# A change to a kernel

A Trainium2 kernel in raw Bass. Each change is traced through the code before it is run; then its result is given, and at the end why.

## The inputs

From the reference program:

~~~python
D_MODEL = 1024
BATCH = 1
SEQ = 512
DEPTH = 2
CHUNK = 64
Q_BLOCK = 128
HEAD_DIM = 64
N_HEADS_DIFF = 4
DIFF_V_DIM = 2 * HEAD_DIM
N_HEADS_SB = 8
N_HEADS_FOX = 8
W_DIFF = N_HEADS_DIFF * DIFF_V_DIM
W_SB = N_HEADS_SB * HEAD_DIM
W_FOX = N_HEADS_FOX * HEAD_DIM
D_MIX = W_DIFF + W_SB + W_FOX
ROT_DIM = HEAD_DIM // 4
ROPE_THETA = 500000.0
NORM_EPS = 1e-6
IN_SPLITS = [W_DIFF, W_DIFF, W_DIFF, W_DIFF,
             W_SB, W_SB, W_SB, W_SB,
             W_FOX, W_FOX, W_FOX, W_FOX,
             N_HEADS_FOX]
D_IN = sum(IN_SPLITS)
DEPTH_2 = 1
D_RNN = 1024
N_LRU_BLOCKS = 16
LRU_BLOCK = D_RNN // N_LRU_BLOCKS
CONV_WIDTH = 4
LRU_C = 8.0
ATTN_GROUPS = ((128, 1), (512, 4), (2048, 16))
N_GROUPS = len(ATTN_GROUPS)
HEADS_PER_GROUP = 4
HEAD_DIM_2 = 128
ATTN_WIDTH = N_GROUPS * HEADS_PER_GROUP * HEAD_DIM_2
ATTN_OUT_WIDTH = HEADS_PER_GROUP * HEAD_DIM_2
ROPE_DIM = HEAD_DIM_2 // 4
N_BRANCHES = 2
D_FF = ((8 * D_MODEL // 3 + 255) // 256) * 256
EPS = 1e-6
def setup_inputs(seed=0):
    out = dict(first_inputs(seed))
    for name, value in second_inputs(seed + 1).items():
        if name != "x":
            out[name + "_2"] = value
    return out
def setup_inputs(seed=0):
    import zlib
    import numpy as np
    out = dict(_drawn_inputs(seed))
    spreads = {}
    factors = {'diff_subln': 2.907,
     'pre_mix_norm_2': 3.445,
     'b_rg_2': 38.574,
     'b_ig_2': 27.355,
     'post_mix_norm_2': 5.13,
     'pre_ffn_norm_2': 12.353,
     'post_ffn_norm_2': 55.121,
     'conv_b_2': 4.478}
    for name, (base, spread) in spreads.items():
        noise = np.random.default_rng([zlib.crc32(name.encode()), seed]).standard_normal(out[name].shape)
        drawn = base * np.exp(spread * noise) if base else spread * noise
        out[name] = __import__('jax').numpy.asarray(drawn.astype(out[name].dtype))
    for name, factor in factors.items():
        out[name] = (out[name] * factor).astype(out[name].dtype)
    return out
~~~

## The kernel

This version passes the check below. Parts that the changes do not touch are left out, as marked.

~~~python
import math
import numpy as np
import concourse.bass as bass
from concourse import mybir
S, D, P = 512, 1024, 128
TT, DC = S // P, D // P
DEPTH, HD = 2, 64
KINDS = ("diff", "sb", "fox")
ROT1, ROT2 = 16, 32
H2, G2 = 4, 3
D_FF = 2816
FC = D_FF // P
# ... lines 13 to 15 left out
COLS = 512
# ... lines 17 to 23 left out
def plan():
    groups, steps, blocks = [], [], []
    def dense(tag, rows, orient, **more):
        g = dict(tag=tag, n=rows // BC, orient=orient, index=len(groups), first=len(blocks), **more)
# ... lines 28 to 32 left out
        out.append(("drain", len(groups) - 1))
# ... lines 34 to 49 left out
    def tile_by_tile(dense_steps):
        *rest, one, two, drain = dense_steps
        return rest + [blk[:4] + ((j,),) for j in range(4) for blk in (one, two)] + [drain]
    def attention(l, kind):
        return [("att", l, kind, n, part) for n in range(ATT_STEPS[kind]) for part in range(2)]
    def project(tag, l, ki, m=0):
        turn = KINDS[ki] == "diff" and tag == "qk"
        out = dense(tag, DC, "tok" if turn or tag == "v" else "feat", l=l, kind=KINDS[ki], ki=ki, m=m)
        return out + ([("rope", len(groups) - 1)] if turn else [])
    def output(l, ki):
        return [st for m in range(2) for st in dense("o", 4, "tok", l=l, kind=KINDS[ki], ki=ki, m=m)]
    for l in range(DEPTH):
# ... lines 62 to 67 left out
        for ki, kind in enumerate(KINDS):
# ... lines 69 to 75 left out
            else:
                parts = [(project("qk", l, 2, 1), 15), (project("g", l, 2), done)]
                *ahead, block, drain = output(l, 1)
                left = [block, drain]
# ... lines 80 to 88 left out
    steps += dense("xr", DC, "feat", m=0)
    lru = [("lru", part, c) for part in ("decide", "decay", "scale", "scan") for c in range(DC)]
    parts = [(dense("xr", DC, "feat", m=1), DC // 2), (dense("gr", DC, "feat", m=0, which=0), DC),
             (dense("gr", DC, "feat", m=1, which=0), 2 * DC), (dense("gate", DC, "feat", m=0, which=0), 3 * DC + 3),
             (dense("gate", DC, "feat", m=1, which=0), 3 * DC + 6)]
    first_mix = dense("mix", DC, "feat", m=0, which=0)
    steps += weave(parts + [(first_mix[:2], len(lru))], lru) + first_mix[2:]
    steps += dense("mix", DC, "feat", m=1, which=0)
    steps.append(("angles",))
    for g in range(G2):
        for tag in ("q2", "k2"):
            steps += dense(tag, DC, "tok", g=g)
            steps += [("rope", len(groups) - 1)]
        steps += dense("v2", DC, "tok", g=g)
    steps += attention(2, "dil")
    for m in range(2):
        steps += dense("gate", DC, "feat", m=m, which=1)
    for m in range(2):
        steps += dense("mix", 4, "feat", m=m, which=1)
        steps.append(("mixsplit", m))
    steps += dense("o2", DC, "tok", m=0) + tile_by_tile(dense("o2", DC, "tok", m=1))
    steps.append(("post", 2))
    steps.append(("norm", 3))
    for m in range(FC // 2):
        steps += dense("ffn", DC, "feat", m=m)
    steps += dense("down", FC, "tok", m=0) + tile_by_tile(dense("down", FC, "tok", m=1))
    steps.append(("post", 3))
    late, pending = [], None
    for st in steps:
# ... lines 118 to 123 left out
        elif pending is not None and st[0] == "block" and st[4][-1] == 3:
# ... lines 125 to 127 left out
    used, full, use = [0] * 8, [0] * 8, {}
    maps = 0
    def take(key, bank, signal=True):
        use[key] = (bank, used[bank], full[bank] + 1 if signal else None)
        used[bank] += 1
        full[bank] += 1 if signal else 0
# ... lines 134 to 137 left out
    for st in steps:
        if st[0] == "drain":
            g = groups[st[1]]
            for j in range(4):
                take(("dense", st[1], j), j, signal=j < 3)
# ... lines 143 to 159 left out
        elif st[0] == "att":
# ... lines 161 to 194 left out
            if kind == "fox" and factors_at(n, part) is not None:
# ... lines 196 to 225 left out
def build(nc, x, wstream, w_ff, f_bias, lam_vec, subln, gains, post_gains, masks, ident_in, sel_in, rope1, positions,
# ... lines 227 to 230 left out
    def at(name, shape, dt, offset=None):
        size = int(np.prod(shape[1:])) * mybir.dt.size(dt)
        if offset is None:
            offset = cursor[0]
            cursor[0] += (size + 63) // 64 * 64
        return nc.alloc_sbuf_tensor_at(name, list(shape), dt, offset=offset)
    x_res = at("x_res", [P, TT, D], f32)
    vhl = at("vhl", [P, TT, 8, 2, HD], f32r, cursor[0] - TT * D * 4)
    mix = x_res[:, :, :].rearrange("p t (a s) -> p (t a) s", s=S)
    act_at = cursor[0]
    act_hl = at("act_hl", [P, DC, 2, S], f32r)
    y_ffn = at("y_ffn", [P, TT, D], f32, act_at)
# ... lines 243 to 246 left out
    probs = at("probs", [P, 10, S], f32)
    pt_hl = at("pt_hl", [P, 2, TT + 1, S], f32r, probs_at + 4 * S * 4)
    tok_tmp = probs[:, 0:4, :]
    sig = probs[:, 0:8, :]
    ff_in, ff_log = probs[0:8, 4, :], probs[0:8, 5, :]
    probs_t = probs[:, 6:9, :]
# ... lines 253 to 259 left out
    y_acc = at("y_acc", [P, TT, D], f32)
# ... lines 261 to 292 left out
    g_post = at("g_post", [P, D], f32)
# ... lines 294 to 305 left out
    wg = probs[:, 0:4, :].rearrange("p a (b n) -> p (a b) n", n=P)
    bg = at("bg", [P, 2, DC], f32)
    lam8 = at("lam8", [P, 3, DC], f32)
    stat = at("stat", [P, 64], f32)
# ... lines 310 to 315 left out
    bank = [nc.alloc_psum_tensor(f"bank{i}", [P, S], f32) for i in range(8)]
# ... lines 317 to 320 left out
    s_first = nc.alloc_semaphore("first")
    s_dve_step = nc.alloc_semaphore("dve_step")
    s_act_step = nc.alloc_semaphore("act_step")
# ... lines 324 to 338 left out
    s_x_new = nc.alloc_semaphore("x_new")
    s_h_scale = nc.alloc_semaphore("h_scale")
# ... lines 341 to 355 left out
    s_am_done = nc.alloc_semaphore("am_done")
    s_mult_done = nc.alloc_semaphore("mult_done")
    s_lru_val = nc.alloc_semaphore("lru_val")
    s_lru_high = nc.alloc_semaphore("lru_high")
    s_lru_low = nc.alloc_semaphore("lru_low")
    s_lam_log = nc.alloc_semaphore("lam_log")
    s_lam8_ready = nc.alloc_semaphore("lam8_ready")
    s_ang_ready = nc.alloc_semaphore("ang_ready")
    s_sin_done = nc.alloc_semaphore("sin_done")
    s_mix_high = nc.alloc_semaphore("mix_high")
    s_mix_low = nc.alloc_semaphore("mix_low")
    s_hid_val = nc.alloc_semaphore("hid_val")
    s_hid_high = nc.alloc_semaphore("hid_high")
    s_hid_low = nc.alloc_semaphore("hid_low")
# ... lines 370 to 375 stand in the diff
    bank_free = [nc.alloc_semaphore(f"bank_free{i}") for i in range(8)]
    def full(key):
        return bank_full[USE[key][0]], USE[key][2]
    def drained(key):
        return bank_free[USE[key][0]], USE[key][1] + 1
    def earlier(key):
        return bank_free[USE[key][0]], USE[key][1]
    def tile_full(g, j):
        if j < 3:
            return full(("dense", g, j))
        return s_block_used, GROUPS[g]["first"] + GROUPS[g]["n"]
    def bank_of(key):
        return bank[USE[key][0]]
    def freed(key):
        return bank_free[USE[key][0]]
# ... lines 391 to 394 left out
    def group_drained(g):
        return [drained(("dense", g["index"], j)) for j in range(4)]
    def group_turned(g):
        return [drained(("rope", g["index"], j)) for j in range(4)]
    def geometry(kind, a, i):
        first = max(i - 1, 0) if kind == "dil" and a == 0 else 0
        return first, i + 1 - first
# ... lines 402 to 418 left out
        both = vhl[:, j].rearrange("p (q a) h d -> p q (a h) d", a=2)
# ... lines 420 to 434 left out
    LAST = [group("o", l=l, ki=len(KINDS) - 1, m=1)["index"] for l in range(DEPTH)]
    LAST += [group("o2", m=1)["index"], group("down", m=1)["index"]]
    AFTER_NORM = {("qk", 0, 0, 0): 0, ("qk", 1, 0, 0): 1, ("xr", 0, 0, 0): 2, ("ffn", 0, 0, 0): 3}
    def values_before(gi):
        n = 0
        for st in STEPS:
            if st == ("drain", gi):
# ... lines 442 to 455 left out
    def o_end(l, kind):
# ... lines 457 to 459 left out
        return g["first"] + g["n"]
# ... lines 461 to 481 left out
    def whole(t):
        return t if isinstance(t, bass.AP) else t[tuple(slice(None) for _ in t.shape)]
    with nc.Block() as block:
        @block.sync
        def _(sp):
            for t in range(TT):
                sp.dma_start(x_res[:, t, :], x.rearrange("b (t p) d -> p (b t) d", p=P)[:, t, :]).then_inc(x_in[t], 16)
                if t == 0:
                    for dst, src in FIRST:
                        sp.dma_start(whole(dst), whole(src)).then_inc(s_first, 16)
            for b in range(RING):
                if b == 2:
                    for dst, src in CONSTS:
                        sp.dma_start(whole(dst), whole(src)).then_inc(s_consts, 16)
                sp.dma_start(w_raw[:, b, :], wstream[b]).then_inc(loaded[b], 16)
            def q_twice(g):
                for j in (0, 2):
                    p = 2 * g["m"] + j // 2
                    sp.wait_ge(s_qk_high, MARKS["qk_high", (g["index"], j)])
                    for a in range(2):
                        own, other = slice(a * HD, (a + 1) * HD), slice((1 - a) * HD, (2 - a) * HD)
                        sp.dma_start(q_dup[other, p, a, :].bitcast(f32), q_dup[own, p, a, :].bitcast(f32))\
                            .then_inc(s_q_twice[g["m"]], 16)
            twice = {g["first"] + g["n"] - 1 + (1 if g["kind"] == "diff" else 0): g for g in GROUPS if g["tag"] == "qk"}
            for b in range(RING, NB):
                sp.wait_ge(s_block_used, b - RING + 1)
                sp.dma_start(w_raw[:, b % RING, :], wstream[b]).then_inc(loaded[b % RING], 16)
# ... lines 509 to 517 stand in the diff
                pool.wait_ge(s_high_done, b + 1)
                nc.gpsimd.tensor_tensor(
                    w_hl[:, slot, 1].rearrange("p c n -> p (c n)"), w_raw[:, slot, :],
                    w_hl[:, slot, 0].rearrange("p c n -> p (c n)").bitcast(f32),
                    ALU.subtract).then_inc(s_low_done, 1)
            with pool.Fori(0, NB // RING) as turn:
                for slot in range(RING):
                    low(turn * RING + slot, slot)
            for b in range(NB // RING * RING, NB):
                low(b, b % RING)
        @block.tensor
        def _(pe):
            def three(out_ap, hi, lo, feat, start, stop):
                (wh, wl), (ah, al) = hi, lo
                if feat:
# ... lines 533 to 538 left out
            def product(b, gi, k, tiles):
                g = GROUPS[gi]
                A, w = operand(g), w_hl[:, b % RING]
                if tiles[0] == 0:
# ... lines 543 to 545 left out
                    if g["tag"] == "mix":
                        if g["which"] == 0:
                            pe.wait_ge(s_lru_low, last)
                        else:
                            pe.wait_ge(*drained(("Y", 2, "dil", last - 1)))
# ... lines 551 to 554 left out
                if tiles[0] == 0 and (g["tag"], g.get("l", 0), g.get("ki", 0), g.get("m", 0)) in AFTER_NORM:
                    for c in range(k * BC, (k + 1) * BC):
                        pe.wait_ge(*drained(("norm", AFTER_NORM[g["tag"], g.get("l", 0), g.get("ki", 0), g.get("m", 0)], c)))
                if tiles[0] == 0:
                    pe.wait_ge(s_low_done, b + 1)
                for j in tiles:
                    if k == 0:
                        if earlier(("dense", gi, j))[1] > 0:
                            pe.wait_ge(*earlier(("dense", gi, j)))
                    js = slice(j * P, (j + 1) * P)
                    for cc in range(BC):
                        c, feat = k * BC + cc, g["orient"] == "feat"
                        ws, as_ = (js, slice(None)) if feat else (slice(None), js)
                        mm = three(bank[j][:, :], (w[:, 0, cc, ws], w[:, 1, cc, ws]),
                                   (A[:, c, 0, as_], A[:, c, 1, as_]), feat,
                                   start=(c == 0), stop=(c == g["n"] * BC - 1))
                    if k == g["n"] - 1 and j < 3:
                        mm.then_inc(filled(("dense", gi, j)), 1)
                if tiles[-1] == 3:
                    mm.then_inc(s_block_used, 1)
            def keep_busy(done, n):
                pe.wait_ge(*drained(done))
                for _ in range(n):
                    pe.matmul(bank[0][:, :], mask_b[:, len(MASKS), :], mask_b[:, 0:4, :].rearrange("p a n -> p (a n)"),
                              start=True, stop=True)
            def norm_turn(i, part):
                if i > 0 and part == 0:
                    keep_busy(("dense", LAST[i - 1], 0), 10)
# ... lines 583 to 585 left out
                for t in range(TT):
                    if part == 0 and i > 0 and t > 0:
                        keep_busy(("dense", LAST[i - 1], 0), 5)
                    if part == 0:
                        pe.wait_ge(s_h_rows, i * TT + t + 1)
                    for c in NORM_CHUNKS[part]:
                        tr = pe.matmul(bank_of(("norm", i, c))[:, t * P:(t + 1) * P], x_res[:, t, c * P:(c + 1) * P],
# ... lines 593 to 595 left out
                if i > 0 and part == 0:
                    keep_busy(("dense", LAST[i - 1], 0), 4)
# ... lines 598 to 618 left out
            def scores(l, kind, n):
                p, i = n // 4, row_tile(kind, n)
                for a in unit_maps(kind):
                    first, nb = geometry(kind, a, i)
# ... lines 623 to 625 left out
                    rows, keys = slice(i * P, (i + 1) * P), slice(first * P, (first + nb) * P)
# ... lines 627 to 634 left out
                    masked = [kb for kb in range(first, first + nb) if mask_of(kind, a, i, kb)]
                    for kb in masked:
                        cols = slice((kb - first) * P, (kb - first + 1) * P)
                        mm = pe.matmul(to[:, cols], mask_b[:, len(MASKS), :],
# ... lines 639 to 641 left out
            def turn(l, kind, n, a):
# ... lines 643 to 646 left out
                pe.wait_ge(*drained(("S", l, kind, n, 1 if kind == "diff" else a)))
                for kb in range(nb):
                    tr = pe.transpose(to[:, kb * P:(kb + 1) * P],
                                      probs[:, p_slot(kind, n, a), kb * P:(kb + 1) * P], ident[:, :])
                tr.then_inc(filled(("T", l, kind, n, a)), 1)
            def values(l, kind, n):
# ... lines 653 to 656 left out
                for a in value_maps(kind):
                    first, nb = geometry(kind, a, i)
                    pe.wait_ge(*drained(("T", l, kind, n, a)))
                    slot = USE["map", l, kind, n, a] % 3
                    for kb in range(nb):
                        keys = slice(kb * P, (kb + 1) * P)
                        v, at_ = (v2, (a * H2 + p) * P) if kind == "dil" else (vv, p * P)
                        mm = pe.matmul(to[:, 0:P], probs_t[:, slot, keys], v[:, first + kb, at_:at_ + P],
# ... lines 665 to 667 left out
            def pair_values(l, kind, p, a):
                if earlier(("O", l, kind, p, a))[1] > 0:
                    pe.wait_ge(*earlier(("O", l, kind, p, a)))
                pe.wait_ge(*drained(("T", l, kind, 4 * p + 3, a)))
                for kb in range(TT):
                    to = bank[BO][:, kb * P:S].rearrange("p (i q) -> p i q", q=P)
# ... lines 674 to 687 left out
            def heads_turn(l, kind, p):
# ... lines 689 to 691 left out
                pe.wait_ge(*drained(("O", l, kind, 4 * p + 3)))
# ... lines 693 to 706 left out
            for st in STEPS:
# ... lines 708 to 720 left out
                elif st[0] == "att":
                    _, l, kind, n, part = st
                    if part == 0:
# ... lines 724 to 738 left out
                        if kind == "fox" and factors_at(n, part) is not None:
                            row_factors(l, kind, factors_at(n, part))
                    else:
# ... lines 742 to 747 left out
                        if kind == "fox" and factors_at(n, part) is not None:
                            row_factors(l, kind, factors_at(n, part))
                        if n in HEADS_AT[kind] and kind in ("diff", "dil"):
                            heads_turn(l, kind, HEADS_AT[kind].index(n))
        @block.scalar
        def _(act):
            step = [0]
            def link(ins):
                step[0] += 1
                ins.then_inc(s_act_step, 1)
                act.wait_ge(s_act_step, step[0])
            def high(b):
                if b >= NB:
                    return
# ... lines 762 to 771 stand in the diff
                                            ACT.Exp, scale=-0.5)
            def norm_row(i, t):
                if i == 0:
# ... lines 775 to 781 stand in the diff
                    act.wait_ge(s_setup, 1)
                    for t in range(TT):
                        norm_row(0, t)
                    act.wait_ge(s_first, 16 * len(FIRST))
                act.dma_start(g_post[:, :], post_gains[i:i + 1, :].partition_broadcast(P)).then_inc(s_gain_in, 16)
                if i > 0:
                    act.wait_ge(s_block_used, norm_blocks(i))
            def norm_high(i, part):
                for c in NORM_CHUNKS[part]:
                    act.wait_ge(*full(("norm", i, c)))
                    nc.scalar.activation(act_hl[:, c, 0, :], bank_of(("norm", i, c))[:, :], ACT.Copy,
                                         scale=g_pre[:, i, c:c + 1]).then_inc(s_norm_high, 1)
            def forget(l):
                act.wait_ge(*full(("ff", l)))
                nc.scalar.activation(ff_log, bank_of(("ff", l))[32:40, :], ACT.Copy).then_inc(s_ff_low, 1)
                act.wait_ge(*drained(("ff", l)))
# ... lines 798 to 802 left out
            def drain(gi):
# ... lines 804 to 817 left out
                for j in range(4):
                    act.wait_ge(*tile_full(gi, j))
                    ps = bank[j]
                    done = freed(("dense", gi, j))
# ... lines 822 to 846 left out
                    elif tag == "ffn" and j < 2:
# ... lines 848 to 850 left out
                        nc.scalar.activation(probs[:, j, :], ps[:, :], ACT.Silu).then_inc(done, 1)
                    elif tag == "ffn":
                        n = 2 * g["m"] + j - 2
                        act.wait_ge(s_hid_val, n + 1)
                        nc.scalar.activation(hid_hl[:, n, 0, :], probs[:, j, :], ACT.Copy).then_inc(s_hid_high, 1)
                if tag == "g":
                    act.preload_act_table_set("sigmoid_and_others" if g["kind"] == "sb" else "natural_log_exp_and_others")
            def qk_high(g, j, ps):
                p, heads_ = 2 * g["m"] + j // 2, (slice(0, HD), slice(HD, P))
# ... lines 860 to 868 left out
            def rope(gi):
                g = GROUPS[gi]
                for j in range(4):
# ... lines 872 to 878 left out
                    nc.scalar.activation(dst[:, g["g"] * H2 + j, :], ps[:, :], ACT.Copy, scale=scale)\
                        .then_inc(freed(("rope", gi, j)), 1)
            def soften(l, kind, n):
# ... lines 882 to 884 left out
                for a in unit_maps(kind):
                    _, nb = geometry(kind, a, row_tile(kind, n))
                    row = probs[:, p_slot(kind, n, a), 0:nb * P]
# ... lines 888 to 897 left out
                    nc.scalar.activation(ps if in_bank else row, ps, ACT.Exp, bias=nmax[:, par, b:b + 1],
                                         accum_out=sums[:, par, a:a + 1])\
                        .then_inc(s_soft if in_bank else freed(("S", l, kind, n, a)), 1)
            def turned(l, kind, n, a):
# ... lines 902 to 919 left out
                nc.scalar.activation(probs_t[:, m % 3, 0:nb * P], ps, ACT.Copy).then_inc(freed(("T", l, kind, n, a)), 1)
            def row_rms(l, n):
                act.wait_ge(s_pv_done, USE["map", l, "diff", n, 0] + 1)
                link(nc.scalar.activation(y_sq[:, :], bank[BO][:, 0:P], ACT.Square, accum_out=stat[:, 16:17]))
                link(nc.scalar.activation(stat[:, 17:18], stat[:, 16:17], ACT.Ln, bias=eps[:, 0:1], scale=1.0 / P))
                nc.scalar.activation(stat[:, 18 + n % 2:19 + n % 2], stat[:, 17:18], ACT.Exp, scale=-0.5)\
                    .then_inc(s_rms, 1)
            def y_half(l, kind, p, a):
# ... lines 928 to 930 left out
                rows, other = (slice(a * HD, (a + 1) * HD) for a in (a, 1 - a))
                nc.scalar.activation(raw_of(kind)[rows, p, 1, :], bank[BO][other, :], ACT.Copy).then_inc(s_y_half, 1)
            def heads(l, kind, p):
                if kind == "dil":
                    act.wait_ge(*full(("Y", l, kind, p)))
                    ps = bank_of(("Y", l, kind, p))
                    src = ps[:, :]
                else:
                    if kind == "diff":
                        act.wait_ge(*drained(("Y", l, kind, p)))
                    else:
                        act.wait_ge(s_gated, MARKS["gated", (l, kind, p)])
                    src = y_tmp[:, :]
                if p == 0 and kind in ("diff", "dil") and (l, kind) != (0, KINDS[0]):
                    act.wait_ge(s_block_used, o_end(l, kind))
                nc.scalar.activation(y_of(kind)[:, p, 0, :], src, ACT.Copy).then_inc(s_y_high, 1)
            def lru(part, c):
                if part == "decide":
# ... lines 949 to 953 left out
                    nc.scalar.activation(xpad[:, c, PAD:], bank_of(("r", c))[:, :], ACT.Sigmoid,
                                         bias=bg[:, 0, c:c + 1]).then_inc(freed(("r", c)), 1)
# ... lines 956 to 958 left out
                    nc.scalar.activation(probs[:, 4 + c % 2, :], bank_of(("i", c))[:, :], ACT.Sigmoid,
                                         bias=bg[:, 1, c:c + 1]).then_inc(freed(("i", c)), 1)
                elif part == "decay":
                    act.wait_ge(*drained(("r", c)))
# ... lines 963 to 967 left out
                elif part == "scale":
                    act.wait_ge(s_am_done, c + 1)
                    nc.scalar.activation(lru_am[:, c, 1, :], lru_am[:, c, 1, :], ACT.Sqrt, scale=-1.0)\
                        .then_inc(s_mult_done, 1)
                else:
                    act.wait_ge(s_lru_val, c + 1)
                    nc.scalar.activation(lru_hl[:, c, 0, :], gelu[:, c, :], ACT.Copy).then_inc(s_lru_high, 1)
            def first_half(i):
                y = y_ffn if i == 3 else y_acc
                if i == 2:
                    act.wait_ge(s_mix_low, DC)
                    act.dma_start(x_res[:, :, :], x_spill).then_inc(s_x_back, 16)
                for t in range(TT):
                    act.wait_ge(*drained(("dense", LAST[i] - 1, t)))
# ... lines 982 to 994 stand in the diff
                    norm_row(i + 1, TT - 1)
            for st in STEPS:
                if st[0] == "block":
                    if st[4][0] == 0:
                        high(st[1] + 2)
                elif st[0] == "drain":
                    drain(st[1])
                    if st[1] + 1 in LAST:
                        first_half(LAST.index(st[1] + 1))
                elif st[0] == "norm":
                    norm(st[1])
                elif st[0] == "normturn":
                    if st[1:] == (0, 0):
                        high(0)
# ... lines 1009 to 1040 left out
                elif st[0] == "spill":
                    act.dma_start(x_spill, x_res[:, :, :]).then_inc(s_spilled, 16)
                    if st[1] == 2:
                        act.dma_start(wg, w_gates).then_inc(s_wg_in, 16)
                elif st[0] == "xback":
                    act.wait_ge(s_pv_done, USE["map", st[1], "fox", 3, 1] + 1)
                    src = x_spill if st[1] else x.rearrange("b (t p) d -> p (b t) d", p=P)
                    act.dma_start(x_res[:, :, :], src).then_inc(s_x_back, 16)
# ... lines 1049 to 1053 left out
                elif st[0] == "mixsplit":
                    for c in range(4 * st[1], 4 * st[1] + 4):
                        act.wait_ge(*drained(("dense", group("mix", m=st[1], which=1)["index"], c % 4)))
# ... lines 1057 to 1060 left out
        def _(dve):
            step = [0]
            def link(ins):
                step[0] += 1
                ins.then_inc(s_dve_step, 1)
                dve.wait_ge(s_dve_step, step[0])
# ... lines 1067 to 1074 left out
            def setup_constants():
                dve.wait_ge(s_consts, 16 * len(CONSTS))
                link(nc.vector.tensor_copy(sel_r[:, :], sel[:, :]))
                for l in range(DEPTH):
                    link(nc.vector.tensor_scalar(sub_g[:, l:l + 1], sub_g[:, l:l + 1], 1.0 - LAM_INIT[l], None, ALU.mult))
                for a, rows in enumerate((slice(HD, P), slice(0, HD))):
                    link(nc.vector.memset(q_low[rows, :, a, :].bitcast(f32), 0.0))
            def norm_row(i, t):
                dve.wait_ge(s_h_scale, i * TT + t + 1)
                nc.vector.tensor_scalar(diag[:, t, :], ident[:, :], stat[:, 8 + t:9 + t], None, ALU.mult)\
# ... lines 1085 to 1090 left out
            def norm_low(i, part):
                for c in NORM_CHUNKS[part]:
                    dve.wait_ge(s_norm_high, i * DC + c + 1)
                    nc.vector.scalar_tensor_tensor(
                        out=act_hl[:, c, 1, :], in0=bank[4 + c % 4][:, :], scalar=g_pre[:, i, c:c + 1],
                        in1=act_hl[:, c, 0, :].bitcast(f32), op0=ALU.mult, op1=ALU.subtract)\
                        .then_inc(freed(("norm", i, c)), 1)
            def forget_weights(l):
# ... lines 1099 to 1102 left out
                link(nc.vector.tensor_tensor(prod, lv[:, l, 0::2, :], lv[:, l, 1::2, :], ALU.mult))
                nc.vector.tensor_reduce(lam[:, 0:2], prod, AX.X, ALU.add).then_inc(s_lam_dots, 1)
            def forget(l):
                dve.wait_ge(s_ff_low, l + 1)
                ps = bank_of(("ff", l))
                nc.vector.scalar_tensor_tensor(out=ff_in, in0=ps[0:8, :], scalar=fb[0:8, l:l + 1], in1=ff_log,
                                               op0=ALU.add, op1=ALU.add).then_inc(freed(("ff", l)), 1)
                dve.wait_ge(s_lam_exp, l + 1)
                link(nc.vector.tensor_tensor(lam[:, 5:6], lam[:, 3:4], lam[:, 2:3], ALU.subtract))
                link(nc.vector.tensor_scalar(lam[:, 4:5], lam[:, 5:6], -LAM_INIT[l], None, ALU.add))
                dve.wait_ge(s_ff_log, l + 1)
                dve.wait_ge(*drained(("ff", l)))
                link(nc.vector.scalar_tensor_tensor(out=ff_in, in0=ff_in, scalar=0.0, in1=ff_log,
                                                    op0=ALU.min, op1=ALU.subtract))
                link(nc.vector.tensor_tensor_scan(ckf[0:8, :], ones[0:8, 0:1].broadcast_to([8, S]), ff_in,
                                                  0.0, ALU.mult, ALU.subtract))
# ... lines 1119 to 1122 left out
            def drain(gi, tiles=range(4)):
                g = GROUPS[gi]
                tag = g["tag"]
                if tag == "qk" and g["orient"] == "feat":
                    for j in range(4):
                        qk_low(g, j, ("dense", gi, j))
                    return
                if tag == "v" and g["kind"] != "diff":
                    for j in range(4):
                        dve.wait_ge(s_v_high, MARKS["v_high", (gi, j)])
                        nc.vector.tensor_tensor(v_parts(j, False), bank[j][:, :].rearrange("p (q a d) -> p q a d", a=2, d=HD),
                                                v_parts(j, True).bitcast(f32), ALU.subtract)\
                            .then_inc(freed(("dense", gi, j)), 1)
# ... lines 1136 to 1138 left out
                for j in tiles:
                    if tag == "ffn" and j < 2:
                        continue
                    dve.wait_ge(*tile_full(gi, j))
                    ps = bank[j]
                    done = freed(("dense", gi, j))
                    if tag == "o":
                        dst = y_acc[:, j, g["m"] * COLS:(g["m"] + 1) * COLS]
                        if g["ki"] == 0:
                            nc.vector.tensor_copy(dst, ps[:, :]).then_inc(done, 1)
                        else:
                            dve.wait_ge(*drained(("dense", group("o", l=g["l"], ki=g["ki"] - 1, m=g["m"])["index"], j)))
                            nc.vector.tensor_tensor(dst, ps[:, :], dst, ALU.add).then_inc(done, 1)
                    elif tag == "o2":
                        nc.vector.tensor_copy(y_acc[:, j, g["m"] * COLS:(g["m"] + 1) * COLS], ps[:, :]).then_inc(done, 1)
                    elif tag == "down":
                        nc.vector.tensor_copy(y_ffn[:, j, g["m"] * COLS:(g["m"] + 1) * COLS], ps[:, :]).then_inc(done, 1)
                    elif tag == "mix":
                        gates = group("gate", m=g["m"], which=g["which"])["index"]
                        dve.wait_ge(*drained(("dense", gates, j)))
                        dst = mix[:, 4 * g["m"] + j, :]
                        if g["which"] == 0:
                            nc.vector.tensor_tensor(dst, ps[:, :], dst, ALU.mult).then_inc(done, 1)
                        else:
                            link(nc.vector.tensor_tensor(y_tmp[:, :], ps[:, :], sig[:, 4 * g["m"] + j, :], ALU.mult))
                            nc.vector.tensor_tensor(dst, dst, y_tmp[:, :], ALU.add).then_inc(done, 1)
                            dve.wait_ge(*drained(("dense", gi, j)))
                    elif tag == "ffn":
                        n = 2 * g["m"] + j - 2
                        dve.wait_ge(*drained(("dense", gi, j - 2)))
                        if n - 1 > 0:
                            dve.wait_ge(s_hid_low, n - 1)
                        link(nc.vector.tensor_tensor(probs[:, j, :], ps[:, :], probs[:, j - 2, :], ALU.mult))
                        dve.sem_inc(s_hid_val, 1)
                        dve.sem_inc(done, 1)
                        dve.wait_ge(s_hid_high, n + 1)
                        nc.vector.tensor_tensor(hid_hl[:, n, 1, :], probs[:, j, :], hid_hl[:, n, 0, :].bitcast(f32),
                                                ALU.subtract).then_inc(s_hid_low, 1)
            def qk_low(g, j, key):
                p, heads_ = 2 * g["m"] + j // 2, (slice(0, HD), slice(HD, P))
                dve.wait_ge(s_qk_high, MARKS["qk_high", (g["index"], j)])
                ps = bank_of(key)
                for a, rows in enumerate(heads_):
                    if j % 2 == 0:
                        ins = nc.vector.scalar_tensor_tensor(
                            out=q_low[rows, p, a, :], in0=ps[rows, :], scalar=HD ** -0.5,
                            in1=q_dup[rows, p, a, :].bitcast(f32), op0=ALU.mult, op1=ALU.subtract)
# ... lines 1186 to 1188 left out
                ins.then_inc(freed(key), 1)
# ... lines 1190 to 1193 left out
            def rope(gi, nth):
                g = GROUPS[gi]
                for t in range(TT):
                    dve.wait_ge(*drained(("dense", gi, t)))
# ... lines 1198 to 1200 left out
                nh, half = COLS // F, table.shape[3]
                rows = tok_tmp.rearrange("p t (h f) -> p t h f", f=F)
                r1, r2 = rows[:, :, :, 0:half], rows[:, :, :, half:2 * half]
                c = table[:, 0].unsqueeze(2).broadcast_to([P, TT, nh, half])
                s = table[:, 1].unsqueeze(2).broadcast_to([P, TT, nh, half])
                tmp = y_tok[:, 0:2, :, :].rearrange("p a t f -> p (a t f)").rearrange(
                    "p (k t h f) -> p k t h f", k=4, t=TT, h=nh)
                link(nc.vector.tensor_tensor(tmp[:, 0], r1, c, ALU.mult))
                link(nc.vector.tensor_tensor(tmp[:, 1], r2, s, ALU.mult))
                link(nc.vector.tensor_tensor(tmp[:, 2], r2, c, ALU.mult))
                link(nc.vector.tensor_tensor(tmp[:, 3], r1, s, ALU.mult))
                link(nc.vector.tensor_tensor(r1, tmp[:, 0], tmp[:, 1], ALU.subtract))
                nc.vector.tensor_tensor(r2, tmp[:, 2], tmp[:, 3], ALU.add).then_inc(s_roped, 1)
                dve.wait_ge(s_roped, nth)
            def stick(l, kind, n, a):
                _, nb = geometry(kind, a, row_tile(kind, n))
                row = probs[:, p_slot(kind, n, a), 0:nb * P - 1]
# ... lines 1218 to 1220 left out
                link(nc.vector.tensor_tensor_scan(back, back, zero[:, 0:1].broadcast_to([P, nb * P]), 1.0, ALU.mult, ALU.add))
                nc.vector.tensor_tensor(row, ps[:, 1:nb * P], row, ALU.mult).then_inc(freed(("S", l, kind, n, a)), 1)
            def maxima(l, kind, n):
                par = n % 2
                for a in unit_maps(kind):
# ... lines 1226 to 1228 left out
                    if kind == "dil":
                        link(nc.vector.tensor_reduce(stat[:, 32 + a:33 + a], ps[:, 0:nb * P], AX.X, ALU.max))
# ... lines 1231 to 1233 left out
                if kind == "dil":
                    nc.vector.tensor_reduce(nmax[:, par, 0:1], stat[:, 32:35], AX.X, ALU.max, negate=True)\
                        .then_inc(s_rows_max, 1)
            def inverses(l, kind, n):
                par = n % 2
                if kind == "diff":
                    dve.wait_ge(*drained(("S", l, kind, n, 0)))
                    dve.wait_ge(s_soft, MARKS["soft", (l, kind, n, 1)])
                else:
                    for a in unit_maps(kind):
                        dve.wait_ge(*drained(("S", l, kind, n, a)))
                if kind == "dil":
                    link(nc.vector.tensor_reduce(stat[:, 36:37], sums[:, par, 0:3], AX.X, ALU.add))
                    link(nc.vector.reciprocal(rinv[:, n % 4, 0:1], stat[:, 36:37]))
# ... lines 1248 to 1252 left out
                if kind == "diff":
                    _, nb = geometry(kind, 0, row_tile(kind, n))
                    r0, r1 = probs[:, p_slot(kind, n, 0), 0:nb * P], bank_of(("S", l, kind, n, 1))[:, 0:nb * P]
                    link(nc.vector.tensor_tensor(rinv[:, n % 4, 1:2], rinv[:, n % 4, 1:2], lam[:, 4:5], ALU.mult))
                    link(nc.vector.tensor_scalar(r0, r0, rinv[:, n % 4, 0:1], None, ALU.mult))
                    nc.vector.scalar_tensor_tensor(out=r0, in0=r1, scalar=rinv[:, n % 4, 1:2], in1=r0,
                                                   op0=ALU.mult, op1=ALU.add).then_inc(freed(("S", l, kind, n, 1)), 1)
            def turned(l, kind, n, a):
                _, nb = geometry(kind, a, row_tile(kind, n))
                ps = bank_of(("T", l, kind, n, a))[:, 0:nb * P]
                done = freed(("T", l, kind, n, a))
# ... lines 1264 to 1274 left out
            def outputs(l, kind, n):
# ... lines 1276 to 1278 left out
                o = bank[BO]
                done = freed(("O", l, kind, n))
                if kind == "diff":
                    dve.wait_ge(s_rms, MARKS["rms", (l, kind, n)])
                    nc.vector.tensor_scalar(dst, o[:, 0:P], stat[:, 18 + n % 2:19 + n % 2], None, ALU.mult).then_inc(done, 1)
                    return
                nc.vector.tensor_scalar(dst, o[:, 0:P], rinv[:, n % 4, 0:1], None, ALU.mult).then_inc(done, 1)
            def y_whole(l, kind, p, a):
                rows = slice(a * HD, (a + 1) * HD)
                dve.wait_ge(s_y_half, MARKS["y_half", (l, kind, p, a)])
                raw = raw_of(kind)[rows, p, 1, :]
                link(nc.vector.tensor_tensor(raw, bank[BO][rows, :], raw, ALU.add))
                dve.sem_inc(freed(("O", l, kind, p, a)), 1)
# ... lines 1292 to 1294 left out
            def y_divided(l, kind, p):
                dve.wait_ge(*full(("R", l, kind, p)))
                raw = raw_of(kind)[:, p, 1, :]
                link(nc.vector.tensor_tensor(raw, bank_of(("R", l, kind, p))[:, :], raw, ALU.mult))
                dve.sem_inc(freed(("R", l, kind, p)), 1)
            def gated(l, kind, p):
# ... lines 1301 to 1303 left out
                nc.vector.tensor_tensor(y_tmp[:, :], raw_of(kind)[:, p, 1, :], gate[:, p, :], ALU.mult).then_inc(s_gated, 1)
            def heads_low(l, kind, p):
                if kind == "diff":
                    dve.wait_ge(*drained(("Y", l, kind, p)))
# ... lines 1308 to 1313 left out
            def heads(l, kind, p):
# ... lines 1315 to 1319 left out
                if kind == "dil":
                    dve.wait_ge(s_y_high, MARKS["y_high", (l, kind, p)])
                    nc.vector.tensor_tensor(y_hl[:, p, 1, :], ps[:, :], y_hl[:, p, 0, :].bitcast(f32), ALU.subtract)\
                        .then_inc(freed(("Y", l, kind, p)), 1)
# ... lines 1324 to 1327 left out
                nc.vector.scalar_tensor_tensor(out=y_tmp[:, :], in0=ps[:, :], scalar=sub_g[:, l:l + 1], in1=gate[:, p, :],
                                               op0=ALU.mult, op1=ALU.mult).then_inc(freed(("Y", l, kind, p)), 1)
            def convolve(c):
# ... lines 1331 to 1334 left out
                link(nc.vector.tensor_scalar(dst, xpad[:, c, 1:1 + S], cw[:, c, 0:1], cb[:, c:c + 1], ALU.mult, ALU.add))
                for j in range(1, 3):
                    link(nc.vector.scalar_tensor_tensor(out=dst, in0=xpad[:, c, 1 + j:1 + j + S], scalar=cw[:, c, j:j + 1],
                                                        in1=dst, op0=ALU.mult, op1=ALU.add))
                nc.vector.scalar_tensor_tensor(out=dst, in0=xpad[:, c, 4:4 + S], scalar=cw[:, c, 3:4], in1=dst,
                                               op0=ALU.mult, op1=ALU.add).then_inc(s_conv_done, 1)
# ... lines 1341 to 1344 left out
            def lru(part, c):
                if part == "decide":
                    if c == 0:
                        dve.wait_ge(s_lam_log, 1)
                        link(nc.vector.tensor_scalar(lam8[:, 2], lam8[:, 0], -1.0, 0.0, ALU.mult, ALU.max))
                        link(nc.vector.tensor_tensor(lam8[:, 2], lam8[:, 2], lam8[:, 1], ALU.add))
                        nc.vector.tensor_scalar(lam8[:, 2], lam8[:, 2], -8.0, None, ALU.mult).then_inc(s_lam8_ready, 1)
# ... lines 1352 to 1357 left out
                    dve.wait_ge(*drained(("i", c)))
                    nc.vector.tensor_tensor(xc[:, c, :], probs[:, 4 + c % 2, :], xc[:, c, :], ALU.mult).then_inc(s_ix_done, 1)
                elif part == "decay":
                    dve.wait_ge(s_exp_done, c + 1)
                    link(nc.vector.tensor_tensor(probs_t[:, 0, :], lru_am[:, c, 0, :], lru_am[:, c, 0, :], ALU.mult))
                    nc.vector.scalar_tensor_tensor(out=lru_am[:, c, 1, :], in0=probs_t[:, 0, :], scalar=1.0,
                                                   in1=lru_am[:, c, 1, :], op0=ALU.add, op1=ALU.mult).then_inc(s_am_done, 1)
                    dve.wait_ge(s_am_done, c + 1)
                elif part == "scan":
# ... lines 1367 to 1373 left out
                    link(nc.vector.tensor_tensor(xc[:, c, :], lru_am[:, c, 1, :], xc[:, c, :], ALU.mult))
                    link(nc.vector.tensor_tensor_scan(xpad[:, c, PAD:], lru_am[:, c, 0, :], xc[:, c, :], 0.0, ALU.mult, ALU.add))
                    nc.vector.tensor_tensor(gelu[:, c, :], xpad[:, c, PAD:], gelu[:, c, :], ALU.mult).then_inc(s_lru_val, 1)
# ... lines 1377 to 1381 left out
            def angles():
                link(nc.vector.tensor_copy(posf[:, :], posi[:, :]))
                hf = ROT2 // 2
                link(nc.vector.tensor_tensor(ang[:, :, :], posf[:, :].unsqueeze(2).broadcast_to([P, TT, hf]),
                                             invf[:, :].unsqueeze(1).broadcast_to([P, TT, hf]), ALU.mult))
                big = 1.5 * 2.0 ** 23
                hi, mid = 6.28125, 0.00193500518798828125
                low = 2 * math.pi - hi - mid
                for s, (off, add) in enumerate(((0.25, math.pi / 2), (0.0, 0.0))):
                    link(nc.vector.tensor_scalar(turns[:, s], ang[:, :, :], 1 / (2 * math.pi), off, ALU.mult, ALU.add))
                    link(nc.vector.tensor_scalar(turns[:, s], turns[:, s], big, None, ALU.add))
                    link(nc.vector.tensor_scalar(turns[:, s], turns[:, s], -big, None, ALU.add))
                    link(nc.vector.scalar_tensor_tensor(out=red[:, s], in0=turns[:, s], scalar=-hi, in1=ang[:, :, :],
                                                        op0=ALU.mult, op1=ALU.add))
                    for part in (mid, low):
                        link(nc.vector.scalar_tensor_tensor(out=red[:, s], in0=turns[:, s], scalar=-part, in1=red[:, s],
                                                            op0=ALU.mult, op1=ALU.add))
                    link(nc.vector.tensor_scalar(red[:, s], red[:, s], add, None, ALU.add))
                PI = 3.1415925
# ... lines 1401 to 1417 stand in the diff
                    norm_row(i + 1, TT - 1)
            setup()
            ropes = 0
            for st in STEPS:
                if st[0] == "drain":
                    if st[1] not in LAST:
                        drain(st[1])
                elif st[0] == "norm":
                    norm(st[1])
                elif st[0] == "normturn":
                    norm_low(*st[1:])
                    if st[1:] == (0, 1):
                        setup_constants()
                    if st[1] < DEPTH and st[2] == 1:
# ... lines 1432 to 1439 left out
                elif st[0] == "att":
                    _, l, kind, n, part = st
                    if part == 0:
# ... lines 1443 to 1445 left out
                        if kind == "fox" and factors_at(n - 1, 0) is not None:
# ... lines 1447 to 1458 left out
                    else:
# ... lines 1460 to 1464 left out
                        if kind == "fox" and factors_at(n, part) is not None:
# ... lines 1466 to 1489 left out
def kernel(**inputs):
# ... lines 1491 to 1495 left out
    def by_chunk(v):
        v = v.reshape(v.shape[:-1] + (-1, P))
        return np.ascontiguousarray(np.moveaxis(v, -1, 0))
    def columns(g):
# ... lines 1500 to 1510 left out
        if tag in ("q2", "k2", "v2"):
            at = 2 * D + G2 * COLS * ("q2", "k2", "v2").index(tag) + COLS * g["g"]
            return w2[:, at:at + COLS]
        if tag == "ffn":
            h = slice(g["m"] * COLS // 2, (g["m"] + 1) * COLS // 2)
            return np.concatenate([a["w_ffn_gate_2"][0][:, h], a["w_ffn_up_2"][0][:, h]], axis=1)
        c = slice(g["m"] * COLS, (g["m"] + 1) * COLS)
        if tag == "xr":
            return w2[:, c]
        if tag == "gr":
            return w2[:, D:2 * D][:, c]
        if tag == "gate":
            at = 2 * D + 3 * G2 * COLS + D * g["which"]
            return w2[:, at:at + D][:, c]
# ... lines 1525 to 1573 left out
    for name, v in given.items():
        given[name] = v = np.ascontiguousarray(v)
        args[name] = nc.dram_tensor(name, v.shape, mybir.dt.from_np(v.dtype), kind="ExternalInput").ap()
    args["x_spill"] = nc.dram_tensor("x_spill", (P, TT, D), mybir.dt.float32, kind="Internal").ap()
    args["out"] = nc.dram_tensor("out", (1, S, D), mybir.dt.float32, kind="ExternalOutput").ap()
    build(nc, **args)
    return run_bass_kernel_spmd(nc, [given], core_ids=[0]).results[0]["out"]
~~~

## The check

Each version is built for the chip and then run in the instruction-level simulator with its race detector on. The run must end, and the outputs must be finite and agree with the reference within bounds. A version can fail by a data race, a semaphore race, a deadlock, NaN or inf, wrong values, a read of memory that it has not written, or a refusal by the build. The simulator fills memory that was never written with NaN and refuses most reads of bytes that still belong to an earlier tile.

## Change 1, to the kernel above

~~~diff
--- before.py
+++ after.py
@@ -370,6 +370,8 @@
     s_x_back = nc.alloc_semaphore("x_back")
     s_stored = nc.alloc_semaphore("stored")
     s_y_scale = nc.alloc_semaphore("y_scale")
+    s_half_squares = nc.alloc_semaphore("half_squares")
+    s_squared = nc.alloc_semaphore("squared")
     s_setup = nc.alloc_semaphore("setup")
     loaded = [nc.alloc_semaphore(f"loaded{i}") for i in range(RING)]
     bank_full = [nc.alloc_semaphore(f"bank_full{i}") for i in range(8)]
@@ -509,9 +511,12 @@
                 if b - RING in twice:
                     q_twice(twice[b - RING])
             for t in range(TT):
-                sp.wait_ge(s_x_new, 3 * TT + t + 1)
-                sp.dma_start(out.rearrange("b (t p) d -> p (b t) d", p=P)[:, t, :], x_res[:, t, :]).then_inc(s_stored, 16)
-            sp.wait_ge(s_stored, 16 * TT)
+                for m in range(2):
+                    sp.wait_ge(s_x_new, 3 * TT + 2 * t + m + 1)
+                    cols = slice(m * D // 2, (m + 1) * D // 2)
+                    sp.dma_start(out.rearrange("b (t p) d -> p (b t) d", p=P)[:, t, cols], x_res[:, t, cols])\
+                        .then_inc(s_stored, 16)
+            sp.wait_ge(s_stored, 2 * 16 * TT)
         @block.gpsimd
         def _(pool):
             def low(b, slot):
@@ -762,10 +767,11 @@
                 act.wait_ge(loaded[b % RING], 16 * (b // RING + 1))
                 nc.scalar.activation(w_hl[:, b % RING, 0].rearrange("p c n -> p (c n)"), w_raw[:, b % RING, :],
                                      ACT.Copy).then_inc(s_high_done, 1)
-            def row_scale(src, t, at_, first=None):
-                lo = 0 if first is None else D // 2
-                link(nc.scalar.activation(probs[:, 0:2, :].rearrange("p a s -> p (a s)")[:, lo:D], src[:, t, lo:D],
+            def row_scale(src, t, at_, first=None, squared=None):
+                link(nc.scalar.activation(probs[:, 0:2, :].rearrange("p a s -> p (a s)")[:, 0:src.shape[-1]], src,
                                           ACT.Square, accum_out=stat[:, at_ + t:at_ + t + 1]))
+                if squared is not None:
+                    act.sem_inc(squared, 1)
                 link(nc.scalar.activation(stat[:, at_ + 4 + t:at_ + 5 + t], stat[:, at_ + t:at_ + t + 1], ACT.Ln,
                                           bias=eps[:, 0:1] if first is None else first, scale=1.0 / D))
                 return nc.scalar.activation(stat[:, at_ + 8 + t:at_ + 9 + t], stat[:, at_ + 4 + t:at_ + 5 + t],
@@ -775,7 +781,7 @@
                     act.wait_ge(x_in[t], 16)
                 else:
                     act.wait_ge(s_x_new, (i - 1) * TT + t + 1)
-                row_scale(x_res, t, 0).then_inc(s_h_scale, 1)
+                row_scale(x_res[:, t, :], t, 0).then_inc(s_h_scale, 1)
             def norm(i):
                 if i == 0:
                     act.preload_act_table_set("natural_log_exp_and_others")
@@ -982,13 +988,18 @@
                     link(nc.scalar.activation(probs[:, 0, :], y[:, t, 0:D // 2], ACT.Square,
                                               accum_out=stat[:, 40 + t:41 + t]))
                 link(nc.scalar.activation(stat[:, 44:48], stat[:, 40:44], ACT.Identity, bias=eps[:, 0:1], scale=1.0 / D))
+                act.sem_inc(s_half_squares, 1)
             def post(i):
-                y = y_ffn if i == 3 else y_acc
                 if i >= 2:
                     act.preload_act_table_set("natural_log_exp_and_others")
                 for t in range(TT):
-                    act.wait_ge(*drained(("dense", LAST[i], t)))
-                    row_scale(y, t, 20, stat[:, 44 + t:45 + t]).then_inc(s_y_scale, 1)
+                    if i >= 2:
+                        act.wait_ge(*tile_full(LAST[i], t))
+                        half, squared = bank[t][:, :], s_squared
+                    else:
+                        act.wait_ge(*drained(("dense", LAST[i], t)))
+                        half, squared = y_acc[:, t, D // 2:D], None
+                    row_scale(half, t, 20, stat[:, 44 + t:45 + t], squared).then_inc(s_y_scale, 1)
                     if i < 3 and t > 0:
                         norm_row(i + 1, t - 1)
                 if i < 3:
@@ -1401,17 +1412,38 @@
                 nc.vector.tensor_scalar(red[:, :, :, :], red[:, :, :, :], PI, -PI, ALU.min, ALU.max).then_inc(s_ang_ready, 1)
             def post(i):
                 y = y_ffn if i == 3 else y_acc
+                one, two = slice(0, D // 2), slice(D // 2, D)
                 dve.wait_ge(s_gain_in, 16 * (i + 1))
+                dve.wait_ge(s_half_squares, i + 1)
+                for t in range(TT):
+                    link(nc.vector.tensor_tensor(y[:, t, one], y[:, t, one], g_post[:, one], ALU.mult))
+                def with_gain(t):
+                    if i >= 2:
+                        dve.wait_ge(s_squared, (i - 2) * TT + t + 1)
+                        link(nc.vector.tensor_tensor(y[:, t, two], bank[t][:, :], g_post[:, two], ALU.mult))
+                        dve.sem_inc(freed(("dense", LAST[i], t)), 1)
+                    else:
+                        drain(LAST[i], range(t, t + 1))
+                        dve.wait_ge(*drained(("dense", LAST[i], t)))
+                        link(nc.vector.tensor_tensor(probs[:, 2 + t % 2, :], y[:, t, two], g_post[:, two], ALU.mult))
+                def scaled(t, cols, src):
+                    return nc.vector.scalar_tensor_tensor(out=x_res[:, t, cols], in0=src, scalar=stat[:, 28 + t:29 + t],
+                                                          in1=x_res[:, t, cols], op0=ALU.mult, op1=ALU.add)
+                with_gain(0)
                 if i < 3:
                     dve.wait_ge(s_x_back, 16 * (i + 1))
-                drain(LAST[i], range(1))
                 for t in range(TT):
                     if t + 1 < TT:
-                        drain(LAST[i], range(t + 1, t + 2))
+                        with_gain(t + 1)
                     dve.wait_ge(s_y_scale, i * TT + t + 1)
-                    link(nc.vector.scalar_tensor_tensor(out=y[:, t, :], in0=y[:, t, :], scalar=stat[:, 28 + t:29 + t],
-                                                        in1=g_post[:, :], op0=ALU.mult, op1=ALU.mult))
-                    nc.vector.tensor_tensor(x_res[:, t, :], x_res[:, t, :], y[:, t, :], ALU.add).then_inc(s_x_new, 1)
+                    if i == 2:
+                        scaled(t, slice(0, D), y[:, t, :]).then_inc(s_x_new, 1)
+                    elif i == 3:
+                        scaled(t, one, y[:, t, one]).then_inc(s_x_new, 1)
+                        scaled(t, two, y[:, t, two]).then_inc(s_x_new, 1)
+                    else:
+                        link(scaled(t, one, y[:, t, one]))
+                        scaled(t, two, probs[:, 2 + t % 2, :]).then_inc(s_x_new, 1)
                     if i < 3 and t > 0:
                         norm_row(i + 1, t - 1)
                 if i < 3:
~~~

### Trace

1. The diff, hunk by hunk.
 - Two semaphores are added: `s_half_squares` and `s_squared`.
 - SP output: one store per tile becomes two per tile, 512 columns each. Waits are `3 * TT + 2 * t + m + 1`, and the final `s_stored` wait becomes 128.
 - `row_scale` takes a source AP and an optional semaphore raised after the Square. Scratch is `probs[:, 0:2, :]`, and `norm_row` passes `x_res[:, t, :]`.
 - ACT `first_half` ends with an increment of `s_half_squares`. For i >= 2, ACT `post` squares `bank[t]`; otherwise it squares the second half of `y_acc`.
 - DVE `post` multiplies the first half of y by `g_post` in place, and the second half into y (i >= 2) or `probs[:, 2 + t % 2, :]` (i < 2). It then does one fused scale-and-add into `x_res`.

2. Shapes and operands of `row_scale`. For `x_res[:, t, :]` the last dimension is 1024, so scratch is columns 0:1024 of slots 0 and 1. For `bank[t][:, :]` or `y_acc[:, t, D // 2:D]` it is 512, which is slot 0 only. The bank is one fp32 [128, 512] tile. The Trainium skill (PSUM page) lets ScalarE and VectorE read PSUM, and the DVE multiply has only one PSUM input. All of these are legal.

3. Does the gain spoil the mean square? `first_half(i)` reads `y[:, t, 0:D // 2]` through `link`, and a linked Identity fills stat 44:48. Only then does `act.sem_inc(s_half_squares, 1)` run, giving counts 1, 2, 3, 4 for i = 0..3. DVE waits `i + 1` before `y[:, t, one]` is overwritten. The second half is squared from the raw bank, or from `y_acc` two, which DVE only reads for i < 2. The squares are therefore of ungained values. The result x + (y*g)*scale equals the old x + (y*scale)*g up to rounding.

4. Who fills y before the first loop? `LAST[i] - 1` is the m = 0 group, drained by DVE. ACT waits each `drained(("dense", LAST[i] - 1, t))` before squaring, so DVE's in-place read is ordered behind its own earlier unlinked copy through ACT. The gain is held by `s_gain_in >= 16 * (i + 1)`. The next gain load is issued from ACT's `norm(i + 1)`, after `norm_row(i + 1, TT - 1)` waited for the last `s_x_new` of post i. Every `g_post` read is linked before that. No overwrite reaches a live gain.

5. Bank traffic for i = 2, t = 0. ACT waits `tile_full(LAST[2], 0)`, squares bank 0, waits its link, and raises `s_squared` to 1. DVE waits 1, multiplies from bank 0, waits its link, and raises the bank's free semaphore. For t = 3 the wait is 4; for i = 3 they run 5 to 8. ACT and DVE thus never read the same bank together: ACT may be in bank 1 while DVE is in bank 0. The PSUM page says a collision needs the same bank and quadrant. PE filling bank t+1 is also elsewhere.

6. Could `keep_busy` write bank 0 during a read? It waits `drained(("dense", LAST[i - 1], 0))`. That count now comes after DVE's linked read, which itself follows ACT's finished square. Each LAST bank gets exactly one increment: by `dve.sem_inc` for i >= 2, or inside `drain(LAST[i], range(t, t + 1))` for i < 2. The DVE step loop skips LAST drains, so the totals match the plan.

7. Does the reversed order of ACT and DVE make a cycle? For i = 2:
 - ACT: square 0, scale 0, square 1, scale 1, then `norm_row(3, 0)`, which waits `s_x_new` 9.
 - DVE: `with_gain(0)` needs squared 1; `with_gain(1)` needs squared 2; then scale 0 and `s_x_new` becomes 9. Both squares precede ACT's wait.
 - DVE at t = 1 needs squared 3, reached in ACT's trip t = 2, which first passes the `norm_row(3, 0)` wait already met. DVE's `norm_row(3, 0)` needs `s_h_scale` from that same ACT call.
 - Last trip: no gain for t = 4; ACT's trailing `norm_row(3, 3)` waits 12, which DVE gives after scale 3.

 No cycle appears. For i < 2 ACT waits on DVE's drain instead, which `with_gain(t)` issues with no wait on later ACT work.

8. Are probs slots 2 and 3 free for i < 2? Earlier attention transposes of probs stand before the `o` matmuls on PE, and DVE's drain waits for those matmuls, so the old reads are done. ACT scratch stays in slots 0 and 1. Afterwards `wg` (slots 0 to 3) is loaded by ACT at the spill with `st[1] == 2`, and `tok_tmp` is refilled by later drains. Both follow ACT's wait on `s_x_new` of tile 3, which is raised by the op that reads the slot. Some attention lines are left out, and nothing printed shows an outstanding user.

9. Reuse between tiles: `scaled(0, two, probs[:, 2])` is unlinked, and `with_gain(2)` rewrites slot 2. Between them stand `drain(LAST[i], range(2, 3))`, whose DVE op raises the bank semaphore, and `dve.wait_ge(*drained(...))`. The PSUM page calls VectorE's queue strict FIFO. That later op's increment, waited on before the write, thus stands behind the earlier read. The hazard closes.

10. `x_res` for i = 3: DVE reads what its own post 2 wrote without a link. In between, DVE's `norm_row(3, t)` waits `s_h_scale`, raised by ACT after `s_x_new`. PE's reads in norm 3 end before `norm_low` can pass `s_norm_high`. For i < 3 `s_x_back` is still waited before the first `scaled`; `with_gain(0)`, moved ahead of it, does not touch `x_res`.

11. Output counts. Posts 0 to 2 give 4 each, so 12. Post 3 gives 13 (tile 0, half 0), 14, up to 20. SP waits 12 + 2t + m + 1: first 13, middle 17 (t = 2, m = 0), last 20. Increments come from one FIFO engine in that order, and the two halves touch disjoint columns. Eight stores of 16 total 128, and only the total is waited.

12. Remaining stat columns: 20+t, 24+t and 28+t for post, 40..47 for the first half, and 0..11 for norm rows. They do not overlap. `s_y_scale` still counts i*4 + t + 1 and orders the DVE scalar read.

13. The riskiest new access is DVE's read of `bank[t]` beside ACT's square; `s_squared`, raised only after the linked Square, closes it. Next is the slot reuse in step 9, closed by the drain wait. No fault follows from the printed lines, so the forecast is a pass.

Verdict before the run: it passes the check (chance of passing: 86 in 100).

### Result

The version passed the check. It also gave the right result on a Trainium2 chip.

## Why change 1 passed

A near version failed with a data race:

~~~text
PsumBankConflict: PSUM bank conflict (core 0): Activation READ(bank0) and the earlier DVE READ(bank0) both use PSUM bank 0, partitions 0-31, and nothing orders them: the earlier instruction is DVE instruction #1283 and engine Activation is only synchronized with DVE instructions through #1278.
Prior Instruction I-17521 : DVE TensorTensor wait:S[bank_full0]>=75 out=[dt.float32@y_acc_61_set+512:[[4096, 128], [1, 512]]] in=[dt.float32@bank0_set:[[512, 128], [1, 512]], dt.float32@g_post_92_set+512:[[1024, 128], [1, 512]]] op=AluOpType.mult  update:S[dve_step]++1
[cut]
~~~

From that version to this one:

~~~diff
--- before.py
+++ after.py
@@ -372,4 +372,5 @@
     s_y_scale = nc.alloc_semaphore("y_scale")
     s_half_squares = nc.alloc_semaphore("half_squares")
+    s_squared = nc.alloc_semaphore("squared")
     s_setup = nc.alloc_semaphore("setup")
     loaded = [nc.alloc_semaphore(f"loaded{i}") for i in range(RING)]
@@ -767,7 +768,9 @@
                 nc.scalar.activation(w_hl[:, b % RING, 0].rearrange("p c n -> p (c n)"), w_raw[:, b % RING, :],
                                      ACT.Copy).then_inc(s_high_done, 1)
-            def row_scale(src, t, at_, first=None):
+            def row_scale(src, t, at_, first=None, squared=None):
                 link(nc.scalar.activation(probs[:, 0:2, :].rearrange("p a s -> p (a s)")[:, 0:src.shape[-1]], src,
                                           ACT.Square, accum_out=stat[:, at_ + t:at_ + t + 1]))
+                if squared is not None:
+                    act.sem_inc(squared, 1)
                 link(nc.scalar.activation(stat[:, at_ + 4 + t:at_ + 5 + t], stat[:, at_ + t:at_ + t + 1], ACT.Ln,
                                           bias=eps[:, 0:1] if first is None else first, scale=1.0 / D))
@@ -993,9 +996,9 @@
                     if i >= 2:
                         act.wait_ge(*tile_full(LAST[i], t))
-                        half = bank[t][:, :]
+                        half, squared = bank[t][:, :], s_squared
                     else:
                         act.wait_ge(*drained(("dense", LAST[i], t)))
-                        half = y_acc[:, t, D // 2:D]
-                    row_scale(half, t, 20, stat[:, 44 + t:45 + t]).then_inc(s_y_scale, 1)
+                        half, squared = y_acc[:, t, D // 2:D], None
+                    row_scale(half, t, 20, stat[:, 44 + t:45 + t], squared).then_inc(s_y_scale, 1)
                     if i < 3 and t > 0:
                         norm_row(i + 1, t - 1)
@@ -1417,6 +1420,7 @@
                 def with_gain(t):
                     if i >= 2:
-                        dve.wait_ge(*tile_full(LAST[i], t))
+                        dve.wait_ge(s_squared, (i - 2) * TT + t + 1)
                         link(nc.vector.tensor_tensor(y[:, t, two], bank[t][:, :], g_post[:, two], ALU.mult))
+                        dve.sem_inc(freed(("dense", LAST[i], t)), 1)
                     else:
                         drain(LAST[i], range(t, t + 1))
@@ -1433,6 +1437,4 @@
                         with_gain(t + 1)
                     dve.wait_ge(s_y_scale, i * TT + t + 1)
-                    if i >= 2:
-                        dve.sem_inc(freed(("dense", LAST[i], t)), 1)
                     if i == 2:
                         scaled(t, slice(0, D), y[:, t, :]).then_inc(s_x_new, 1)
~~~

The place most open to a break is the `i >= 2` path of `post`, where ACT and DVE both read `bank[t]`. ACT runs Square on it, then `link` waits for that Square, then `act.sem_inc(squared, 1)` runs. DVE waits `s_squared` at `(i - 2) * TT + t + 1`, which is 1 to 4 for i = 2 and 5 to 8 for i = 3, before its multiply. The two reads of one bank are therefore in series, and the engines overlap only on different banks.

The near version had DVE wait `tile_full(LAST[i], t)`, the same condition as ACT. The message names exactly that pair: Activation reading bank0 and the DVE TensorTensor with `g_post` that waits `bank_full0>=75`, writing y_acc at +512, with nothing ordering them. Two reads count: the deciding rule is the Trainium skill's PSUM page, which says ScalarE and VectorE on one bank and quadrant collide even read against read, and the message enforces it.

The bank's release also moved. In the near version it followed the wait on `s_y_scale`; now it follows DVE's linked multiply, which itself follows ACT's finished Square, so `earlier` and `keep_busy` waits still cover both readers. The run confirms the pass in the simulator, and the result says the chip agreed.

The trace in hindsight. The forecast was right. Step 5 decided it: it ordered the two reads of `bank[t]` through `s_squared`, with counts 1 to 4 and 5 to 8 that recount correctly. Step 6 closed the earlier release of the bank. Step 1 is loose in one place: DVE issues one fused scale-and-add per tile only for i = 2, and the other posts issue one for each half.

Step 8 rested partly on left-out attention lines for the earlier users of probs slots 2 and 3. Step 9 leaned on the page's strict FIFO for the reuse of slot 2, with the drain's increment standing behind the older read. The pass settles both doubts for the simulator's checks, along with the cycle question of step 7 and the store counts of step 11, 13 to 20 and 128.

To carry over. When a change lets ScalarE and VectorE both take a matmul result straight from PSUM, check that one engine's read waits on the finish of the other's, even if both only read, and that the bank is released after both.
